# A change to a kernel

A Trainium2 kernel in Tile. Each change is traced through the code before it is run; then its result is given, and at the end why.

## The inputs

From the reference program:

~~~python
D_MODEL = 1024
BATCH = 1
SEQ = 512
DEPTH = 1
N_HEADS = 16
N_KV_HEADS = 2
GROUP = N_HEADS // N_KV_HEADS
HEAD_DIM = 64
WINDOW = 128
BLOCK = 128
ATTN_SCALE = 1.0 / math.sqrt(HEAD_DIM)
NEG_INF = -1e30
POOL_WINDOWS = (2, 4, 8, 16)
N_POOL_GROUPS = len(POOL_WINDOWS)
POOL_GROUP = 128
POOL_W = N_POOL_GROUPS * POOL_GROUP
Q_W = N_HEADS * HEAD_DIM
KV_W = N_KV_HEADS * HEAD_DIM
IN_W = Q_W + 2 * KV_W + POOL_W + 2 * D_MODEL
SPLITS = (Q_W, Q_W + KV_W, Q_W + 2 * KV_W, Q_W + 2 * KV_W + POOL_W, Q_W + 2 * KV_W + POOL_W + D_MODEL)
PEER_HEADS = 8
N_KEYS = 128
N_EXPERTS = N_KEYS * N_KEYS
D_KEY = 256
D_HALF = D_KEY // 2
PEER_TOPK = 16
PEER_CHUNK = 128
EPS = 1e-5
MIX_WIDTH = D_MODEL
ATTN_WIDTH = MIX_WIDTH // 2
ATTN_HEADS = ATTN_WIDTH // HEAD_DIM
SGU_WIDTH = MIX_WIDTH - ATTN_WIDTH
SGU_GROUP_DIM = 64
SGU_GROUPS = SGU_WIDTH // SGU_GROUP_DIM
SGU_CHUNK = 128
DILATED_PATTERNS = ((128, 1), (512, 4), (2048, 16))
BLOCK_Q = 128
ROPE_THETA = 500000.0
def setup_inputs(seed=0):
    out = dict(first_inputs(seed))
    for name, value in second_inputs(seed + 1).items():
        if name != "x":
            out[name + "_2"] = value
    return out
def setup_inputs(seed=0):
    import zlib
    import numpy as np
    out = dict(_drawn_inputs(seed))
    spreads = {}
    factors = {'attn_sinks': 5.386, 'sgu_ln_gain_2': 6.123, 'sgu_ln_bias_2': 33.727}
    for name, (base, spread) in spreads.items():
        noise = np.random.default_rng([zlib.crc32(name.encode()), seed]).standard_normal(out[name].shape)
        drawn = base * np.exp(spread * noise) if base else spread * noise
        out[name] = __import__('jax').numpy.asarray(drawn.astype(out[name].dtype))
    for name, factor in factors.items():
        out[name] = (out[name] * factor).astype(out[name].dtype)
    return out
~~~

## The kernel

This version passes the check below.

~~~python
from contextlib import ExitStack
import numpy as np
import concourse.bass as bass
import concourse.tile as tile
from concourse import mybir
from concourse._compat import with_exitstack
F32 = mybir.dt.float32
F32R = mybir.dt.float32r
BF16 = mybir.dt.bfloat16
I32 = mybir.dt.int32
U32 = mybir.dt.uint32
AF = mybir.ActivationFunctionType
OP = mybir.AluOpType
AX = mybir.AxisListType
PSUM = bass.MemoryType.PSUM
S = 512
D = 1024
NT = S // 128
ND = D // 128
NEG = -1e30
NPARK = 64
INV_FREQ = [1.0, 0.1939227432012558, 0.03760603070259094, 0.007292664609849453,
            0.0014142135623842478, 0.00027424818836152554, 5.3182957344688475e-05, 1.0313385246263351e-05]
TWO_PI = [6.28125, 0.0019378662109375, -2.562999725341797e-06, 3.968374517882012e-09]
PI_LO = 3.1415925
def row_bcast(ap, n):
    return bass.AP(tensor=ap.tensor, offset=ap.offset, ap=[[0, 128], [1, n]])
@with_exitstack
def body(ctx: ExitStack, tc: tile.TileContext, A: dict, out: bass.AP):
    nc = tc.nc
    V, SC, PE, GP, SY = nc.vector, nc.scalar, nc.tensor, nc.gpsimd, nc.sync
    const = ctx.enter_context(tc.tile_pool(name="const", bufs=1, reuse_waits="tile"))
    resid = ctx.enter_context(tc.tile_pool(name="resid", bufs=1, reuse_waits="tile"))
    sm = ctx.enter_context(tc.tile_pool(name="sm", bufs=8, reuse_waits="tile"))
    def cload(name, shape, dt=F32):
        t = const.tile(shape, dt, name="c_" + name)
        SY.dma_start(t, A[name])
        return t
    ident = cload("ident", [128, 128])
    b_in = cload("b_in", [128, 30])
    pool_scale = cload("pool_scale", [128, 4])
    eps = const.tile([128, 2], F32, name="eps")
    V.memset(eps[:, 0:1], 1e-5)
    V.memset(eps[:, 1:2], 1e-6)
    gn = ctx.enter_context(tc.tile_pool(name="gn", bufs=2, reuse_waits="tile"))
    def gain(name):
        g = gn.tile([128, D], F32, name="gain", tag="gain")
        SY.dma_start(g, row_bcast(A[name], D))
        return g
    hres = resid.tile([128, NT, D], F32, name="hres")
    def f(ap):
        return ap.bitcast(F32)
    def rstd_of(ss, n, which):
        sd = sm.tile([128, 1], F32, name="sd")
        SC.activation(sd, ss, AF.Sqrt, bias=eps[:, which:which + 1], scale=1.0 / n)
        r = sm.tile([128, 1], F32, name="rs")
        V.reciprocal(r, sd)
        return r
    def sumsq(junk_pool, x, n):
        junk = junk_pool.tile([128, n], BF16, name="junk", tag="junk", bufs=1)
        ss = sm.tile([128, 1], F32, name="ss")
        SC.activation(junk, x, AF.Square, accum_out=ss)
        return ss
    def split_psum(ps, hi, lo, scale=None):
        if scale is None:
            SC.activation(hi, ps, AF.Copy)
            V.tensor_tensor(lo, ps, f(hi), op=OP.subtract)
        else:
            SC.activation(hi, ps, AF.Copy, scale=scale)
            V.scalar_tensor_tensor(lo, ps, scale, f(hi), op0=OP.mult, op1=OP.subtract)
    wps = []
    def wload(src, shape):
        pool = wps[-1]
        raw = pool.tile(shape, F32, name="wraw", tag="wraw", bufs=3)
        SY.dma_start(raw, src)
        hi = pool.tile(shape, F32R, name="whi", tag="whi")
        SC.activation(hi, raw, AF.Copy)
        lo = pool.tile(shape, F32R, name="wlo", tag="wlo")
        V.tensor_tensor(lo, raw, f(hi), op=OP.subtract)
        return hi, lo
    def mm3(ps, ah, al, bh, bl, start, stop):
        PE.matmul(ps, lhsT=ah, rhs=bh, start=start, stop=False)
        PE.matmul(ps, lhsT=ah, rhs=bl, start=False, stop=False)
        PE.matmul(ps, lhsT=al, rhs=bh, start=False, stop=stop)
    def to_feature(pst, xs_of, hi, lo, nd=ND):
        for t in range(NT):
            xs = xs_of(t)
            sl = slice(t * 128, (t + 1) * 128)
            for c in range(nd // 4):
                ps = pst.tile([128, 4, 128], F32, name="tr", tag="tr")
                for k in range(4):
                    d = 4 * c + k
                    PE.transpose(ps[:, k, :], xs[:, d * 128:(d + 1) * 128], ident)
                split_psum(ps, hi[:, 4 * c:4 * c + 4, sl], lo[:, 4 * c:4 * c + 4, sl])
    def fm_block(ps, wh, wl, xh, xl, nk):
        for k in range(nk):
            mm3(ps, wh[:, k, :], wl[:, k, :], xh[:, k, :], xl[:, k, :], k == 0, k == nk - 1)
    def token_major(pmm, wname, ncol, nk, xh, xl, sink, group=2):
        cols = range(ncol) if isinstance(ncol, int) else ncol
        for c in cols:
            pss = [pmm.tile([128, 512], F32, name="mm", tag="mm") for _ in range(NT)]
            kp0 = 0
            while kp0 < nk // 2:
                kps = range(kp0, min(kp0 + (group if kp0 + group >= nk // 2 else 1), nk // 2))
                ws = {kp: wload(A[wname][c, kp], [128, 2, 512]) for kp in kps}
                for t in range(NT):
                    sl = slice(t * 128, (t + 1) * 128)
                    for kp in kps:
                        wh, wl = ws[kp]
                        for kk in range(2):
                            k = 2 * kp + kk
                            mm3(pss[t], xh[:, k, sl], xl[:, k, sl], wh[:, kk, :], wl[:, kk, :],
                                k == 0, k == nk - 1)
                    if kps[-1] == nk // 2 - 1:
                        sink(c, t, pss[t])
                kp0 = kps[-1] + 1
    with ExitStack() as st:
        wps.append(st.enter_context(tc.tile_pool(name="wpa", bufs=3, reuse_waits="tile")))
        ft = st.enter_context(tc.tile_pool(name="ft", bufs=2, reuse_waits="tile"))
        zq = st.enter_context(tc.tile_pool(name="zq", bufs=1, reuse_waits="tile"))
        pmm = st.enter_context(tc.tile_pool(name="pmm", bufs=4, space=PSUM, reuse_waits="tile"))
        pst = st.enter_context(tc.tile_pool(name="pst", bufs=2, space=PSUM, reuse_waits="tile"))
        psc = st.enter_context(tc.tile_pool(name="psc", bufs=1, space=PSUM, reuse_waits="tile"))
        xh = ft.tile([128, ND, S], F32R, name="xh", tag="fh")
        xl = ft.tile([128, ND, S], F32R, name="xl", tag="fl")
        poh = zq.tile([128, 4, S], F32R, name="poh")
        pol = zq.tile([128, 4, S], F32R, name="pol")
        with ExitStack() as s1:
            wk = s1.enter_context(tc.tile_pool(name="wkn", bufs=2, reuse_waits="tile"))
            g_mix = gain("g_mix")
            def xs_of(t):
                xt = hres[:, t, :]
                SY.dma_start(xt, A["x"][t * 128:(t + 1) * 128, :])
                r = rstd_of(sumsq(wk, xt, D), D, 0)
                xs = wk.tile([128, D], F32, name="xs")
                V.scalar_tensor_tensor(xs, xt, r, g_mix, op0=OP.mult, op1=OP.mult)
                return xs
            to_feature(pst, xs_of, xh, xl)
        def zblock(blk):
            wh, wl = wload(A["w_in"][blk], [128, ND, 128])
            ps = pmm.tile([128, S], F32, name="mm", tag="mm")
            fm_block(ps, wh, wl, xh, xl, ND)
            return ps
        with ExitStack() as s1:
            zp = s1.enter_context(tc.tile_pool(name="zp", bufs=1, reuse_waits="tile"))
            att = s1.enter_context(tc.tile_pool(name="att", bufs=2, reuse_waits="tile"))
            wk = s1.enter_context(tc.tile_pool(name="wkp", bufs=2, reuse_waits="tile"))
            mask = zp.tile([128, 256], F32, name="mask")
            SY.dma_start(mask, A["mask_swa"])
            sink = zp.tile([128, 16], F32, name="sink")
            SY.dma_start(sink, row_bcast(A["attn_sinks"], 16))
            recip = zp.tile([128, 4, 16], F32, name="recip")
            SY.dma_start(recip, A["pool_recip"])
            qT = zp.tile([128, 8, S], F32, name="qT")
            kT = zp.tile([128, S], F32, name="kT")
            vT = zp.tile([128, S], F32, name="vT")
            vtok = zp.tile([128, NT, 128], F32, name="vtok")
            for blk in [8, 9] + list(range(8)):
                ps = zblock(blk)
                b = b_in[:, blk:blk + 1]
                if blk < 8:
                    V.tensor_scalar(qT[:, blk, :], ps, b, 0.125, op0=OP.add, op1=OP.mult)
                else:
                    SC.activation(kT if blk == 8 else vT, ps, AF.Identity, bias=b)
            tps = pst.tile([128, 4, 128], F32, name="tr", tag="tr")
            for i in range(NT):
                PE.transpose(tps[:, i, :], vT[:, i * 128:(i + 1) * 128], ident)
            V.tensor_copy(vtok, tps)
            oh = ft.tile([128, ND, S], F32R, name="oh", tag="fh")
            ol = ft.tile([128, ND, S], F32R, name="ol", tag="fl")
            for i in range(NT):
                nk = 1 if i == 0 else 2
                k0 = (i + 1 - nk) * 128
                o = att.tile([128, D], F32, name="otok", bufs=1)
                for g in range(2):
                    sl = slice(64 * g, 64 * g + 64)
                    mx = sm.tile([128, 8], F32, name="mx")
                    sb = att.tile([128, 8, 256], F32, name="sb")
                    for h in range(8):
                        sp = psc.tile([128, 256], F32, name="sc", tag="sc")
                        PE.matmul(sp[:, :nk * 128], lhsT=qT[sl, h, i * 128:(i + 1) * 128],
                                  rhs=kT[sl, k0:k0 + nk * 128])
                        V.tensor_tensor_reduce(out=sb[:, h, :nk * 128], in0=sp[:, :nk * 128],
                                               in1=mask[:, 256 - nk * 128:], scale=1.0, scalar=-3.0e38,
                                               op0=OP.add, op1=OP.max, accum_out=mx[:, h:h + 1])
                    sk = sink[:, 8 * g:8 * g + 8]
                    m = sm.tile([128, 8], F32, name="m")
                    V.tensor_tensor(m, mx, sk, op=OP.max)
                    es = sm.tile([128, 8], F32, name="es")
                    V.tensor_tensor(es, sk, m, op=OP.subtract)
                    SC.activation(es, es, AF.Exp)
                    nm = sm.tile([128, 8], F32, name="nm")
                    V.tensor_scalar(nm, m, -1.0, None, op0=OP.mult)
                    sums = sm.tile([128, 8], F32, name="sums")
                    for h in range(8):
                        SC.activation(sb[:, h, :nk * 128], sb[:, h, :nk * 128], AF.Exp,
                                      bias=nm[:, h:h + 1], accum_out=sums[:, h:h + 1])
                    V.tensor_tensor(sums, sums, es, op=OP.add)
                    V.reciprocal(sums, sums)
                    po = psc.tile([128, 8, 64], F32, name="pv", tag="pv")
                    for hp in range(4):
                        tp = pst.tile([128, 4, 128], F32, name="tr", tag="tr")
                        pt = att.tile([128, 4, 128], F32, name="pt")
                        n = 0
                        for h in (2 * hp, 2 * hp + 1):
                            for k in range(nk):
                                PE.transpose(tp[:, n, :], sb[:, h, k * 128:(k + 1) * 128], ident)
                                n += 1
                        V.tensor_copy(pt[:, :n, :], tp[:, :n, :])
                        n = 0
                        for h in (2 * hp, 2 * hp + 1):
                            for k in range(nk):
                                PE.matmul(po[:, h, :], lhsT=pt[:, n, :], rhs=vtok[:, i + 1 - nk + k, sl],
                                          start=(k == 0), stop=(k == nk - 1))
                                n += 1
                    V.tensor_tensor(o[:, g * 512:(g + 1) * 512].rearrange("p (h d) -> p h d", h=8), po,
                                    sums[:, :, None].to_broadcast([128, 8, 64]), op=OP.mult)
                for c in range(2):
                    tp = pst.tile([128, 4, 128], F32, name="tr", tag="tr")
                    for k in range(4):
                        PE.transpose(tp[:, k, :], o[:, (4 * c + k) * 128:(4 * c + k + 1) * 128], ident)
                    split_psum(tp, oh[:, 4 * c:4 * c + 4, i * 128:(i + 1) * 128],
                               ol[:, 4 * c:4 * c + 4, i * 128:(i + 1) * 128])
            wgh, wgl = wload(A["w_pool_grp"], [128, 4, 128])
            for j in range(4):
                ps = zblock(10 + j)
                p = wk.tile([128, 16 + S], F32, name="pz")
                V.memset(p[:, :16], 0.0)
                SC.activation(p[:, 16:], ps, AF.Identity, bias=b_in[:, 10 + j:11 + j])
                prev, step = p, 1
                for lv in range(j + 1):
                    nx = wk.tile([128, 16 + S], F32, name="pw")
                    lo_ = 2 * step - 1
                    V.tensor_tensor(nx[:, lo_:], prev[:, lo_:], prev[:, lo_ - step:16 + S - step], op=OP.add)
                    prev, step = nx, 2 * step
                ad = wk.tile([128, S], F32, name="pad", bufs=1)
                V.scalar_tensor_tensor(ad[:, 16:], prev[:, 32:], 1.0 / step, p[:, 32:], op0=OP.mult, op1=OP.subtract)
                V.tensor_tensor(ad[:, :16], prev[:, 16:32], recip[:, j, :], op=OP.mult)
                V.tensor_tensor(ad[:, :16], ad[:, :16], p[:, 16:32], op=OP.subtract)
                ah = wk.tile([128, S], F32R, name="pah", bufs=1)
                al = wk.tile([128, S], F32R, name="pal", bufs=1)
                split_psum(ad, ah, al)
                ps = pmm.tile([128, S], F32, name="mm", tag="mm")
                mm3(ps, wgh[:, j, :], wgl[:, j, :], ah, al, True, True)
                split_psum(ps, poh[:, j, :], pol[:, j, :], pool_scale[:, j:j + 1])
        with ExitStack() as s1:
            mp = s1.enter_context(tc.tile_pool(name="mp", bufs=1, reuse_waits="tile"))
            wk = s1.enter_context(tc.tile_pool(name="wkm", bufs=2, reuse_waits="tile"))
            mh = mp.tile([128, ND, S], F32R, name="mh")
            ml = mp.tile([128, ND, S], F32R, name="ml")
            for c in range(8):
                sg = []
                for w in range(2):
                    ps = zblock(14 + 8 * w + c)
                    s_ = wk.tile([128, S], F32, name=f"sg{w}")
                    SC.activation(s_, ps, AF.Sigmoid, bias=b_in[:, 14 + 8 * w + c:15 + 8 * w + c])
                    sg.append(s_)
                wh, wl = wload(A["w_attn_up"][c], [128, ND, 128])
                ps = pmm.tile([128, S], F32, name="mm", tag="mm")
                fm_block(ps, wh, wl, oh, ol, ND)
                V.tensor_tensor(sg[0], sg[0], ps, op=OP.mult)
                wh, wl = wload(A["w_pool_up"][c], [128, 4, 128])
                ps = pmm.tile([128, S], F32, name="mm", tag="mm")
                fm_block(ps, wh, wl, poh, pol, 4)
                V.tensor_tensor(sg[1], sg[1], ps, op=OP.mult)
                V.tensor_tensor(sg[0], sg[0], sg[1], op=OP.add)
                split_psum(sg[0], mh[:, c, :], ml[:, c, :])
            def to_h(c, t, ps):
                sl = slice(c * 512, (c + 1) * 512)
                V.tensor_tensor(hres[:, t, sl], hres[:, t, sl], ps, op=OP.add)
            token_major(pmm, "w_o", 2, ND, mh, ml, to_h)
    with ExitStack() as st:
        wp = st.enter_context(tc.tile_pool(name="wpb", bufs=4, reuse_waits="tile"))
        wps.append(wp)
        keep = st.enter_context(tc.tile_pool(name="keep", bufs=1, reuse_waits="tile"))
        dram = st.enter_context(tc.tile_pool(name="dram", bufs=1, space=bass.MemoryType.DRAM))
        hp = st.enter_context(tc.tile_pool(name="hp", bufs=3, reuse_waits="tile"))
        gt = st.enter_context(tc.tile_pool(name="gt", bufs=4, reuse_waits="tile"))
        psh = st.enter_context(tc.tile_pool(name="psh", bufs=2, space=PSUM, reuse_waits="tile"))
        TD = S - 128
        TG = 16
        NG = TD // TG
        wdr = dram.tile([NG, 128, 128, TG], F32, name="wdr")
        park = dram.tile([max(NPARK, 1), 128, TD], F32, name="park")
        gff = gain("g_ffn")
        io = keep.tile([128, 128], F32, name="io")
        SY.dma_start(io, row_bcast(A["iota"], 128))
        xtok = keep.tile([128, D], F32, name="xtok")
        ix = keep.tile([128, 128], I32, name="ix")
        gw0 = keep.tile([128, 128], F32, name="gw0")
        xh = keep.tile([128, ND, S], F32R, name="x2h")
        xl = keep.tile([128, ND, S], F32R, name="x2l")
        with ExitStack() as s1:
            wk = s1.enter_context(tc.tile_pool(name="wk2", bufs=2, reuse_waits="tile"))
            pst = s1.enter_context(tc.tile_pool(name="pst2", bufs=2, space=PSUM, reuse_waits="tile"))
            def xs_of(t):
                xt = hres[:, t, :]
                r = rstd_of(sumsq(wk, xt, D), D, 0)
                xs = xtok if t == 0 else wk.tile([128, D], F32, name="xs")
                V.scalar_tensor_tensor(xs, xt, r, gff, op0=OP.mult, op1=OP.mult)
                return xs
            to_feature(pst, xs_of, xh, xl)
        def h_block(n):
            uh, ul = wload(A["u_cols"][n], [128, ND, 128])
            ps = psh.tile([128, TD], F32, name="hps", tag="hps")
            fm_block(ps, uh, ul, xh[:, :, 128:], xl[:, :, 128:], ND)
            hg = hp.tile([128, TD], F32, name="hg", tag="hg")
            SC.activation(hg, ps, AF.Gelu)
            return hg
        def park_blocks():
            for n in range(NPARK):
                SY.dma_start(park[n], h_block(n))
                yield
        def gather_steps():
            a = keep.tile([128, 128], F32, name="ga")
            for h in range(8):
                hs = slice(16 * h, 16 * h + 16)
                for s_ in range(16 * h, 16 * h + 16):
                    u = gt.tile([128, D], F32, name="gu", tag="gu")
                    GP.indirect_dma_start(out=u, out_offset=None, in_=A["u_experts"],
                                          in_offset=bass.IndirectOffsetOnAxis(ap=ix[:, s_:s_ + 1], axis=0))
                    V.tensor_tensor_reduce(out=u, in0=u, in1=xtok, scale=1.0, scalar=0.0,
                                           op0=OP.mult, op1=OP.add, accum_out=a[:, s_:s_ + 1])
                    yield
                SC.activation(a[:, hs], a[:, hs], AF.Gelu)
                V.tensor_tensor(a[:, hs], a[:, hs], gw0[:, hs], op=OP.mult)
                for s_ in range(16 * h, 16 * h + 16):
                    v = gt.tile([128, D], F32, name="gv", tag="gu")
                    GP.indirect_dma_start(out=v, out_offset=None, in_=A["v_experts"],
                                          in_offset=bass.IndirectOffsetOnAxis(ap=ix[:, s_:s_ + 1], axis=0))
                    V.scalar_tensor_tensor(hres[:, 0, :], v, a[:, s_:s_ + 1], hres[:, 0, :],
                                           op0=OP.mult, op1=OP.add)
                    yield
        parks = park_blocks()
        gathers = gather_steps()
        def spread(gen, n):
            for _ in range(n):
                next(gen, None)
        with ExitStack() as s1:
            rt = s1.enter_context(tc.tile_pool(name="rt", bufs=1, reuse_waits="tile"))
            pmm = s1.enter_context(tc.tile_pool(name="pmm2", bufs=2, space=PSUM, reuse_waits="tile"))
            psc = s1.enter_context(tc.tile_pool(name="psc2", bufs=2, space=PSUM, reuse_waits="tile"))
            psw = s1.enter_context(tc.tile_pool(name="psw", bufs=2, space=PSUM, reuse_waits="tile"))
            sv = rt.tile([128, NT, 16, 16], F32, name="sv")
            si = rt.tile([128, NT, 16, 16], U32, name="si")
            def top16(vals, idx, src, work):
                V.max(vals[:, 0:8], src)
                V.max_index(idx[:, 0:8], vals[:, 0:8], src)
                V.match_replace(work, vals[:, 0:8], src, -3.0e38)
                V.max(vals[:, 8:16], work)
                V.max_index(idx[:, 8:16], vals[:, 8:16], work)
            for hp_ in range(16):
                wh, wl = wload(A["w_query"][hp_], [128, ND, 128])
                ps = pmm.tile([128, S], F32, name="mm", tag="mm")
                fm_block(ps, wh, wl, xh, xl, ND)
                q2 = rt.tile([128, S], F32, name="q2", bufs=2)
                SC.activation(q2, ps, AF.Copy)
                sk = rt.tile([128, 128], F32, name="sk", bufs=2)
                SY.dma_start(sk, A["sub_keys"][hp_])
                ps = psc.tile([128, NT, 128], F32, name="sc", tag="sc")
                for t in range(NT):
                    PE.matmul(ps[:, t, :], lhsT=q2[:, t * 128:(t + 1) * 128], rhs=sk)
                sc = rt.tile([128, NT, 128], F32, name="rsc", bufs=3)
                SC.activation(sc, ps, AF.Copy)
                for t in range(NT):
                    tmp = rt.tile([128, 128], F32, name="rtmp", bufs=2)
                    top16(sv[:, t, hp_, :], si[:, t, hp_, :], sc[:, t, :], tmp)
            for t in range(NT):
                spread(parks, 2)
                sif = rt.tile([128, 16, 16], F32, name="sif", bufs=2)
                V.tensor_copy(sif, si[:, t])
                fv = rt.tile([128, 8, 16], F32, name="fv", bufs=2)
                fi = rt.tile([128, 8, 16], U32, name="fi", bufs=2)
                for h in range(8):
                    cand = rt.tile([128, 16, 16], F32, name="cand", bufs=2)
                    V.tensor_tensor(cand, sv[:, t, 2 * h, :, None].to_broadcast([128, 16, 16]),
                                    sv[:, t, 2 * h + 1, None, :].to_broadcast([128, 16, 16]), op=OP.add)
                    ctmp = rt.tile([128, 256], F32, name="ctmp", bufs=2)
                    top16(fv[:, h, :], fi[:, h, :], cand.rearrange("p a b -> p (a b)"), ctmp)
                spread(parks, 2)
                sel = []
                for w in range(2):
                    ab = rt.tile([128, 128], U32, name=f"ab{w}")
                    fif = fi.rearrange("p h s -> p (h s)")
                    if w == 0:
                        V.tensor_scalar(ab, fif, 4, None, op0=OP.logical_shift_right)
                    else:
                        V.tensor_scalar(ab, fif, 15, None, op0=OP.bitwise_and)
                    abf = rt.tile([128, 128], F32, name=f"abf{w}")
                    V.tensor_copy(abf, ab)
                    eq = rt.tile([128, 8, 16, 16], F32, name="eq")
                    eqf = eq.rearrange("p h s a -> p (h s) a")
                    V.tensor_tensor(eqf, abf[:, :, None].to_broadcast([128, 128, 16]),
                                    io[:, None, 0:16].to_broadcast([128, 128, 16]), op=OP.is_equal)
                    src = sif.rearrange("p (h w) a -> p h w a", w=2)[:, :, w, None, :].to_broadcast([128, 8, 16, 16])
                    V.tensor_tensor(eq, eq, src, op=OP.mult)
                    sl_ = rt.tile([128, 128], F32, name=f"sel{w}")
                    V.tensor_reduce(sl_, eqf, axis=AX.X, op=OP.add)
                    sel.append(sl_)
                gw = gw0 if t == 0 else rt.tile([128, 128], F32, name="gw")
                g3 = gw.rearrange("p (h s) -> p h s", h=8)
                V.tensor_tensor(g3, fv, fv[:, :, 0:1].to_broadcast([128, 8, 16]), op=OP.subtract)
                SC.activation(gw, gw, AF.Exp)
                gs = sm.tile([128, 8], F32, name="gs")
                V.tensor_reduce(gs, g3, axis=AX.X, op=OP.add)
                V.reciprocal(gs, gs)
                V.tensor_tensor(g3, g3, gs[:, :, None].to_broadcast([128, 8, 16]), op=OP.mult)
                if t == 0:
                    ixf = rt.tile([128, 128], F32, name="ixf")
                    V.scalar_tensor_tensor(ixf, sel[0], 128.0, sel[1], op0=OP.mult, op1=OP.add)
                    V.tensor_copy(ix, ixf)
                    continue
                tp = psw.tile([128, 4, 128], F32, name="wps", tag="wps")
                for k, y in enumerate((sel[0], sel[1], gw)):
                    PE.transpose(tp[:, k, :], y, ident)
                sT = rt.tile([128, 3, 128], F32, name="sT", bufs=2)
                SC.activation(sT, tp[:, 0:3, :], AF.Copy)
                nT = rt.tile([128, 3, 128], F32, name="nT", bufs=2)
                SC.activation(nT, tp[:, 0:3, :], AF.Copy, scale=-1.0)
                for q in range(128 // TG):
                    stg = rt.tile([128, 128, TG], F32, name="stg", bufs=2)
                    for c in range(TG // 8):
                        t8 = q * TG + 8 * c
                        oj = rt.tile([128, 8, 128], F32, name="oj", bufs=2)
                        V.tensor_tensor(oj, io[:, None, :].to_broadcast([128, 8, 128]),
                                        sT[:, 1, t8:t8 + 8, None].to_broadcast([128, 8, 128]), op=OP.is_equal)
                        for e in range(2):
                            ps = psw.tile([128, 4, 128], F32, name="wps", tag="wps")
                            for k in range(4):
                                tok = t8 + 4 * e + k
                                og = rt.tile([128, 128], F32, name="og", bufs=4)
                                if k < 2:
                                    V.tensor_scalar(og, io, sT[:, 0, tok:tok + 1], sT[:, 2, tok:tok + 1],
                                                    op0=OP.is_equal, op1=OP.mult)
                                else:
                                    SC.activation(og, io, AF.Abs, bias=nT[:, 0, tok:tok + 1])
                                    SC.activation(og, og, AF.Relu, scale=nT[:, 2, tok:tok + 1],
                                                  bias=sT[:, 2, tok:tok + 1])
                                PE.matmul(ps[:, k, :], lhsT=oj[:, 4 * e + k, :], rhs=og)
                            o = 8 * c + 4 * e
                            SC.activation(stg[:, :, o:o + 4].rearrange("p i t -> p t i"), ps, AF.Copy)
                    SY.dma_start(wdr[(t - 1) * (128 // TG) + q], stg)
                    spread(parks, 2)
        spread(parks, NPARK)
        dn = st.enter_context(tc.tile_pool(name="dn", bufs=2, reuse_waits="tile"))
        wd = st.enter_context(tc.tile_pool(name="wd", bufs=3, reuse_waits="tile"))
        psa = st.enter_context(tc.tile_pool(name="psa", bufs=1, space=PSUM, reuse_waits="tile"))
        acc = [[psa.tile([128, 512], F32, name=f"acc{t}{c}") for c in range(2)] for t in range(3)]
        raws, spl, hgs, hws, wts = {}, {}, {}, {}, {}
        def dload(kind, n):
            if n >= 128:
                return
            if kind == "u":
                if n < NPARK:
                    hg = hp.tile([128, TD], F32, name="hg", tag="hg")
                    SY.dma_start(hg, park[n])
                    hgs[n] = hg
                    return
                pool, src = wp, A["u_cols"][n].rearrange("p k j -> p (k j)")
            else:
                pool, src = wd, A["v_experts"][n * 128:(n + 1) * 128, :]
            raw = pool.tile([128, D], F32, name="wraw", tag="wraw", bufs=3)
            SY.dma_start(raw, src)
            raws[kind, n] = raw
        def dsplit(kind, n):
            if n >= 128 or (kind == "u" and n < NPARK):
                return
            pool = wp if kind == "u" else wd
            raw = raws.pop((kind, n))
            hi = pool.tile([128, D], F32R, name="whi", tag="whi")
            SC.activation(hi, raw, AF.Copy)
            lo = pool.tile([128, D], F32R, name="wlo", tag="wlo")
            V.tensor_tensor(lo, raw, f(hi), op=OP.subtract)
            spl[kind, n] = hi, lo
        def wtile(g):
            if g < 16:
                wt = dn.tile([128, NG, 8, TG], F32, name="wt")
                SY.dma_start(wt, wdr[:, :, 8 * g:8 * g + 8, :].rearrange("g j i t -> j g i t"))
                wts[g] = wt
        def h_stage(n):
            if n >= 128:
                return
            if n >= NPARK:
                uh, ul = [y.rearrange("p (k j) -> p k j", k=ND) for y in spl.pop(("u", n))]
                ps = psh.tile([128, TD], F32, name="hps", tag="hps")
                fm_block(ps, uh, ul, xh[:, :, 128:], xl[:, :, 128:], ND)
                hg = hp.tile([128, TD], F32, name="hg", tag="hg")
                SC.activation(hg, ps, AF.Gelu)
            else:
                hg = hgs.pop(n)
            hw = dn.tile([128, TD], F32, name="hw")
            V.tensor_tensor(hw.rearrange("p (g t) -> p g t", g=NG), hg.rearrange("p (g t) -> p g t", g=NG),
                            wts[n // 8][:, :, n % 8, :], op=OP.mult)
            hh = dn.tile([128, TD], F32R, name="hh")
            hl = dn.tile([128, TD], F32R, name="hl")
            split_psum(hw, hh, hl)
            hws[n] = hh, hl
        def v_stage(n):
            hh, hl = hws.pop(n)
            vh, vl = spl.pop(("v", n))
            for t in range(3):
                sl = slice(t * 128, (t + 1) * 128)
                for c in range(2):
                    cs = slice(c * 512, (c + 1) * 512)
                    mm3(acc[t][c], hh[:, sl], hl[:, sl], vh[:, cs], vl[:, cs], n == 0, n == 127)
        with tc.manual_schedule():
            wtile(0)
            for m in range(3):
                dload("u", m)
                dload("v", m)
            for m in range(2):
                dsplit("u", m)
                dsplit("v", m)
            dsplit("u", 2)
            h_stage(0)
            done = 0
            for n in range(128):
                if n % 8 == 0:
                    wtile(n // 8 + 1)
                dload("u", n + 4 if n >= 0 else 0)
                if n == 0:
                    dload("u", 3)
                dload("v", n + 3)
                dsplit("u", n + 3)
                dsplit("v", n + 2)
                want = int((n + 1) * 1.5) if n < NPARK else int(NPARK * 1.5 + (n + 1 - NPARK) * 2.5)
                spread(gathers, (want - done) // 2)
                h_stage(n + 1)
                v_stage(n)
                spread(gathers, want - done - (want - done) // 2)
                done = want
            spread(gathers, 256)
        for t in range(3):
            for c in range(2):
                cs = slice(c * 512, (c + 1) * 512)
                V.tensor_tensor(hres[:, t + 1, cs], hres[:, t + 1, cs], acc[t][c], op=OP.add)
    with ExitStack() as st:
        wps.append(st.enter_context(tc.tile_pool(name="wpc", bufs=4, reuse_waits="tile")))
        def xs_norm(t, g):
            xt = hres[:, t, :]
            r = rstd_of(sumsq(wk, xt, D), D, 1)
            xs = wk.tile([128, D], F32, name="xs")
            V.scalar_tensor_tensor(xs, xt, r, g, op0=OP.mult, op1=OP.mult)
            return xs
        with ExitStack() as s2:
            wk = s2.enter_context(tc.tile_pool(name="wk3", bufs=2, reuse_waits="tile"))
            ft = s2.enter_context(tc.tile_pool(name="ft3", bufs=1, reuse_waits="tile"))
            tk = s2.enter_context(tc.tile_pool(name="tk3", bufs=1, reuse_waits="tile"))
            s3 = s2.enter_context(ExitStack())
            att = s3.enter_context(tc.tile_pool(name="att3", bufs=2, reuse_waits="tile"))
            pmm = s2.enter_context(tc.tile_pool(name="pmm3", bufs=4, space=PSUM, reuse_waits="tile"))
            pst = s2.enter_context(tc.tile_pool(name="pst3", bufs=2, space=PSUM, reuse_waits="tile"))
            psc = s2.enter_context(tc.tile_pool(name="psc3", bufs=1, space=PSUM, reuse_waits="tile"))
            mask = tk.tile([128, 512], F32, name="mask_d")
            SY.dma_start(mask, A["mask_dil"])
            lng = tk.tile([128, 512], F32, name="lng")
            SY.dma_start(lng, row_bcast(A["sgu_g"], 512))
            lnb = tk.tile([128, 512], F32, name="lnb")
            SY.dma_start(lnb, row_bcast(A["sgu_b"], 512))
            wsT = tk.tile([128, 8, 128], F32, name="wsT")
            SY.dma_start(wsT, A["w_sp"])
            GP.affine_select(out=wsT, in_=wsT, pattern=[[0, 8], [1, 128]], compare_op=OP.is_ge, fill=0.0,
                             base=0, channel_multiplier=-1)
            bsp = tk.tile([128, 8], F32, name="bsp")
            SY.dma_start(bsp, A["b_sp"])
            pos_i = tk.tile([128, NT], I32, name="pos_i")
            SY.dma_start(pos_i, A["positions"])
            pos = tk.tile([128, NT], F32, name="pos")
            V.tensor_copy(pos, pos_i)
            ang = tk.tile([128, NT, 8], F32, name="ang")
            for j in range(8):
                V.tensor_scalar(ang[:, :, j], pos, INV_FREQ[j], None, op0=OP.mult)
            kk = tk.tile([128, NT, 8], F32, name="kk")
            V.tensor_scalar(kk, ang, 1.0 / (2 * np.pi), None, op0=OP.mult)
            V.tensor_scalar(kk, kk, 12582912.0, None, op0=OP.add)
            V.tensor_scalar(kk, kk, -12582912.0, None, op0=OP.add)
            for c_ in TWO_PI:
                V.scalar_tensor_tensor(ang, kk, -c_, ang, op0=OP.mult, op1=OP.add)
            V.tensor_scalar(ang, ang, PI_LO, -PI_LO, op0=OP.min, op1=OP.max)
            sin = tk.tile([128, NT, 1, 8], F32, name="sin")
            cos = tk.tile([128, NT, 1, 8], F32, name="cos")
            SC.activation(sin[:, :, 0, :], ang, AF.Sin)
            an = tk.tile([128, NT, 8], F32, name="an")
            V.tensor_scalar(an, ang, -1.0, None, op0=OP.mult)
            V.tensor_tensor(ang, ang, an, op=OP.max)
            V.tensor_scalar(ang, ang, -1.0, float(np.pi / 2), op0=OP.mult, op1=OP.add)
            SC.activation(cos[:, :, 0, :], ang, AF.Sin)
            xh = ft.tile([128, ND, S], F32R, name="x3h", tag="xh")
            xl = ft.tile([128, ND, S], F32R, name="x3l", tag="xl")
            gfin = gain("ln_final_g")
            gpre = gain("g_pre2")
            def xs_final(t):
                xt = hres[:, t, :]
                r = rstd_of(sumsq(wk, xt, D), D, 0)
                V.scalar_tensor_tensor(xt, xt, r, gfin, op0=OP.mult, op1=OP.mult)
                return xs_norm(t, gpre)
            to_feature(pst, xs_final, xh, xl)
            qk_T = [tk.tile([128, 4, S], F32, name=f"qkT{w}") for w in range(2)]
            va = tk.tile([128, NT, 512], F32, name="va")
            gu = tk.tile([128, NT, 512], F32, name="gu")
            gv = tk.tile([128, NT, 512], F32, name="gv")
            def proj(c, t, ps):
                if c < 2:
                    q = wk.tile([128, 8, 64], F32, name="qtok")
                    SC.activation(q, ps.rearrange("p (h d) -> p h d", h=8), AF.Copy,
                                  scale=0.125 if c == 0 else 1.0)
                    x1, x2 = q[:, :, 0:8], q[:, :, 8:16]
                    cb = cos[:, t].to_broadcast([128, 8, 8])
                    sb_ = sin[:, t].to_broadcast([128, 8, 8])
                    r1 = wk.tile([128, 8, 8], F32, name="r1")
                    r2 = wk.tile([128, 8, 8], F32, name="r2")
                    r3 = wk.tile([128, 8, 8], F32, name="r3")
                    r4 = wk.tile([128, 8, 8], F32, name="r4")
                    V.tensor_tensor(r1, x1, cb, op=OP.mult)
                    V.tensor_tensor(r2, x2, sb_, op=OP.mult)
                    V.tensor_tensor(r3, x2, cb, op=OP.mult)
                    V.tensor_tensor(r4, x1, sb_, op=OP.mult)
                    V.tensor_tensor(x1, r1, r2, op=OP.subtract)
                    V.tensor_tensor(x2, r3, r4, op=OP.add)
                    tp = pst.tile([128, 4, 128], F32, name="tr", tag="tr")
                    qf = q.rearrange("p h d -> p (h d)")
                    for k in range(4):
                        PE.transpose(tp[:, k, :], qf[:, k * 128:(k + 1) * 128], ident)
                    V.tensor_copy(qk_T[c][:, :, t * 128:(t + 1) * 128], tp)
                elif c == 2:
                    SC.activation(va[:, t, :], ps, AF.Copy)
                elif c == 3:
                    SC.activation(gu[:, t, :], ps, AF.Gelu)
                else:
                    y = gv[:, t, :]
                    SC.activation(y, ps, AF.Gelu)
                    st_ = sm.tile([128, 6], F32, name="bst")
                    V.bn_stats(st_, y)
                    ag = sm.tile([128, 2], F32, name="bag")
                    V.bn_aggr(ag, st_)
                    r = rstd_of(ag[:, 1:2], 1, 0)
                    V.tensor_scalar(y, y, ag[:, 0:1], r, op0=OP.subtract, op1=OP.mult)
                    V.tensor_tensor(y, y, lng, op=OP.mult)
                    V.tensor_tensor(y, y, lnb, op=OP.add)
            token_major(pmm, "w_in_2", 5, ND, xh, xl, proj)
            for g in range(8):
                ps = pmm.tile([128, NT, 64], F32, name="mm", tag="mm")
                sl = slice(64 * g, 64 * g + 64)
                PE.matmul(ps, lhsT=wsT[:, g, :], rhs=gv[:, :, sl])
                V.scalar_tensor_tensor(gu[:, :, sl], ps, bsp[:, g:g + 1], gu[:, :, sl], op0=OP.add, op1=OP.mult)
            ch = ft.tile([128, ND, S], F32R, name="ch", tag="xh")
            cl = ft.tile([128, ND, S], F32R, name="cl", tag="xl")
            gcat = gain("g_cat2")
            def cat_rows(t):
                xs = wk.tile([128, D], F32, name="xs")
                o = att.tile([128, 512], F32, name="otok")
                nk = t + 1
                N = nk * 128
                sb = att.tile([128, 8, 512], F32, name="sb", bufs=1)
                mx = sm.tile([128, 8], F32, name="mx")
                for h in range(8):
                    sl = slice(64 * (h % 2), 64 * (h % 2) + 64)
                    sp = psc.tile([128, 512], F32, name="sc", tag="sc")
                    PE.matmul(sp[:, :N], lhsT=qk_T[0][sl, h // 2, t * 128:(t + 1) * 128], rhs=qk_T[1][sl, h // 2, :N])
                    V.tensor_tensor_reduce(out=sb[:, h, :N], in0=sp[:, :N], in1=mask[:, 512 - N:], scale=1.0,
                                           scalar=-3.0e38, op0=OP.add, op1=OP.max, accum_out=mx[:, h:h + 1])
                nm = sm.tile([128, 8], F32, name="nm")
                V.tensor_scalar(nm, mx, -1.0, None, op0=OP.mult)
                sums = sm.tile([128, 8], F32, name="sums")
                for h in range(8):
                    SC.activation(sb[:, h, :N], sb[:, h, :N], AF.Exp, bias=nm[:, h:h + 1],
                                  accum_out=sums[:, h:h + 1])
                V.reciprocal(sums, sums)
                po = psc.tile([128, 8, 64], F32, name="pv", tag="pv")
                for h in range(8):
                    tp = pst.tile([128, 4, 128], F32, name="tr", tag="tr")
                    for k in range(nk):
                        PE.transpose(tp[:, k, :], sb[:, h, k * 128:(k + 1) * 128], ident)
                    pt = att.tile([128, 4, 128], F32, name="pt")
                    V.tensor_copy(pt[:, :nk, :], tp[:, :nk, :])
                    for k in range(nk):
                        PE.matmul(po[:, h, :], lhsT=pt[:, k, :], rhs=va[:, k, h * 64:(h + 1) * 64],
                                  start=(k == 0), stop=(k == nk - 1))
                V.tensor_tensor(o.rearrange("p (h d) -> p h d", h=8), po,
                                sums[:, :, None].to_broadcast([128, 8, 64]), op=OP.mult)
                for y, c in ((o, 0), (gu[:, t, :], 512)):
                    r = rstd_of(sumsq(wk, y, 512), 512, 1)
                    V.scalar_tensor_tensor(xs[:, c:c + 512], y, r, gcat[:, c:c + 512], op0=OP.mult, op1=OP.mult)
                return xs
            to_feature(pst, cat_rows, ch, cl)
            s3.close()
            gpm = gain("post_mix")
            yp = s2.enter_context(tc.tile_pool(name="yp", bufs=1, reuse_waits="tile"))
            yt = yp.tile([128, NT, D], F32, name="yt")
            def to_y(c, t, ps):
                SC.activation(yt[:, t, c * 512:(c + 1) * 512], ps, AF.Copy)
                if c == 1:
                    r = rstd_of(sumsq(wk, yt[:, t, :], D), D, 1)
                    V.scalar_tensor_tensor(yt[:, t, :], yt[:, t, :], r, gpm, op0=OP.mult, op1=OP.mult)
                    V.tensor_tensor(hres[:, t, :], hres[:, t, :], yt[:, t, :], op=OP.add)
            token_major(pmm, "w_out_2", 2, ND, ch, cl, to_y)
        with ExitStack() as s2:
            wk = s2.enter_context(tc.tile_pool(name="wk4", bufs=2, reuse_waits="tile"))
            ft = s2.enter_context(tc.tile_pool(name="ft4", bufs=1, reuse_waits="tile"))
            pmm = s2.enter_context(tc.tile_pool(name="pmm4", bufs=6, space=PSUM, reuse_waits="tile"))
            pst = s2.enter_context(tc.tile_pool(name="pst4", bufs=2, space=PSUM, reuse_waits="tile"))
            xh = ft.tile([128, ND, S], F32R, name="x4h", tag="x4h")
            xl = ft.tile([128, ND, S], F32R, name="x4l")
            gpre = gain("g_pf2")
            to_feature(pst, lambda t: xs_norm(t, gpre), xh, xl)
            gpf = gain("post_ffn")
            fh = ft.tile([128, 22, S], F32R, name="fh")
            fl = ft.tile([128, 22, S], F32R, name="fl")
            for c in range(22):
                wh, wl = wload(A["w_gate"][c], [128, ND, 128])
                ps = pmm.tile([128, S], F32, name="mm", tag="mm")
                fm_block(ps, wh, wl, xh, xl, ND)
                sg = wk.tile([128, S], F32, name="sg")
                SC.activation(sg, ps, AF.Silu)
                wh, wl = wload(A["w_up"][c], [128, ND, 128])
                ps = pmm.tile([128, S], F32, name="mm", tag="mm")
                fm_block(ps, wh, wl, xh, xl, ND)
                V.tensor_tensor(sg, sg, ps, op=OP.mult)
                split_psum(sg, fh[:, c, :], fl[:, c, :])
            yf = ft.tile([128, NT, D], F32, name="yf", tag="x4h")
            def to_f(c, t, ps):
                SC.activation(yf[:, t, c * 512:(c + 1) * 512], ps, AF.Copy)
                if c == 1:
                    r = rstd_of(sumsq(wk, yf[:, t, :], D), D, 1)
                    V.scalar_tensor_tensor(yf[:, t, :], yf[:, t, :], r, gpf, op0=OP.mult, op1=OP.mult)
                    V.tensor_tensor(yf[:, t, :], yf[:, t, :], hres[:, t, :], op=OP.add)
                    SY.dma_start(out[t * 128:(t + 1) * 128, :], yf[:, t, :])
            token_major(pmm, "w_down", 2, 22, fh, fl, to_f)
def _cols(w):
    k, n = w.shape
    return np.ascontiguousarray(w.reshape(k // 128, 128, n // 128, 128).transpose(2, 1, 0, 3))
def _rows(w):
    k, n = w.shape
    return np.ascontiguousarray(w.reshape(k // 256, 2, 128, n // 512, 512).transpose(3, 0, 2, 1, 4))
def _part(v):
    return np.ascontiguousarray(v.reshape(-1, 128).T)
def prepare(I):
    I = {k: np.asarray(v) for k, v in I.items()}
    A = {}
    A["x"] = I["x"].reshape(S, D)
    qperm = np.concatenate([np.concatenate([np.arange(64) + 64 * b, np.arange(64) + 64 * (b + 8)]) for b in range(8)])
    perm = np.concatenate([qperm, np.arange(1024, 3840)])
    A["w_in"] = _cols(I["w_in"][0][:, perm])
    A["b_in"] = _part(I["b_in"][0][perm])
    A["g_mix"] = I["ln_mix_g"][0]
    A["g_ffn"] = I["ln_ffn_g"][0]
    A["g_pre2"] = I["pre_mix_norm_2"][0]
    A["g_cat2"] = np.concatenate([I["attn_out_norm_2"][0], I["sgu_out_norm_2"][0]])
    A["g_pf2"] = I["pre_ffn_norm_2"][0]
    A["pool_scale"] = _part(I["pool_scale"][0])
    A["attn_sinks"] = I["attn_sinks"][0]
    A["w_attn_up"] = _cols(I["w_attn_up"][0])
    A["w_pool_grp"] = np.ascontiguousarray(I["w_pool_grp"][0].transpose(1, 0, 2))
    A["w_pool_up"] = _cols(I["w_pool_up"][0])
    A["w_o"] = _rows(I["w_o"][0])
    A["w_query"] = _cols(I["w_query"][0])
    A["sub_keys"] = I["sub_keys"][0].reshape(16, 128, 128).transpose(0, 2, 1)
    A["u_experts"] = I["u_experts"][0]
    A["u_cols"] = I["u_experts"][0].reshape(128, 128, ND, 128).transpose(0, 3, 2, 1)
    A["v_experts"] = I["v_experts"][0]
    A["ln_final_g"] = I["ln_final_g"]
    A["positions"] = _part(I["positions_2"][0])
    A["w_in_2"] = _rows(I["w_in_2"][0])
    A["sgu_g"] = I["sgu_ln_gain_2"][0]
    A["sgu_b"] = I["sgu_ln_bias_2"][0]
    A["w_sp"] = np.ascontiguousarray(I["sgu_w_spatial_2"][0].transpose(2, 0, 1))
    A["b_sp"] = np.ascontiguousarray(I["sgu_b_spatial_2"][0].T)
    A["w_out_2"] = _rows(I["w_out_2"][0])
    A["post_mix"] = I["post_mix_norm_2"][0]
    A["w_gate"] = _cols(I["w_gate_2"][0])
    A["w_up"] = _cols(I["w_up_2"][0])
    A["w_down"] = _rows(I["w_down_2"][0])
    A["post_ffn"] = I["post_ffn_norm_2"][0]
    A["ident"] = np.eye(128, dtype=np.float32)
    rel = np.arange(128)[:, None] - (np.arange(256)[None, :] - 128)
    A["mask_swa"] = np.where((rel >= 0) & (rel < 128), 0.0, NEG).astype(np.float32)
    dist = np.arange(128)[:, None] + 384 - np.arange(512)[None, :]
    mult = (((dist >= 0) & (dist <= 128)).astype(int) + ((dist >= 0) & (dist % 4 == 0))
            + ((dist >= 0) & (dist % 16 == 0)))
    A["mask_dil"] = np.where(mult > 0, np.log(np.maximum(mult, 1)), NEG).astype(np.float32)
    t1 = np.arange(1, 17)
    A["pool_recip"] = np.broadcast_to(np.stack([1.0 / np.minimum(t1, w) for w in (2, 4, 8, 16)])[None],
                                      (128, 4, 16)).astype(np.float32)
    A["iota"] = np.arange(128, dtype=np.float32)
    return {k: np.ascontiguousarray(v) for k, v in A.items()}
def kernel(**inputs):
    import concourse.bacc as _bacc
    from concourse.bass_utils import run_bass_kernel_spmd as _run
    nc = _bacc.Bacc("TRN2", target_bir_lowering=False, num_devices=1)
    arrays, aps = {}, {}
    for name, a in prepare(inputs).items():
        arrays[f"in_{name}_dram"] = a
        aps[name] = nc.dram_tensor(f"in_{name}_dram", a.shape, mybir.dt.from_np(a.dtype), kind="ExternalInput").ap()
    out = nc.dram_tensor("out_0_dram", (S, D), F32, kind="ExternalOutput").ap()
    with tile.TileContext(nc) as tc:
        body(tc, aps, out)
    r = _run(nc, [arrays], core_ids=[0])
    return r.results[0]["out_0_dram"].reshape(1, S, D)
~~~

## The check

Each version is built for the chip and then run in the instruction-level simulator with its race detector on. The run must end, and the outputs must be finite and agree with the reference within bounds. A version can fail by a data race, a semaphore race, a deadlock, NaN or inf, wrong values, a read of memory that it has not written, or a refusal by the build. The simulator fills memory that was never written with NaN and refuses most reads of bytes that still belong to an earlier tile. Tile gives a tile its slot at its first write; tiles of one tag take their slots in the order in which the code first writes them, while other ready work may be reordered; a deadlock over slots is found when the kernel is built.

## Change 1, to the kernel above

~~~diff
--- before.py
+++ after.py
@@ -118,7 +118,7 @@
         wps.append(st.enter_context(tc.tile_pool(name="wpa", bufs=3, reuse_waits="tile")))
         ft = st.enter_context(tc.tile_pool(name="ft", bufs=2, reuse_waits="tile"))
         zq = st.enter_context(tc.tile_pool(name="zq", bufs=1, reuse_waits="tile"))
-        pmm = st.enter_context(tc.tile_pool(name="pmm", bufs=4, space=PSUM, reuse_waits="tile"))
+        pmm = st.enter_context(tc.tile_pool(name="pmm", bufs=3, space=PSUM, reuse_waits="tile"))
         pst = st.enter_context(tc.tile_pool(name="pst", bufs=2, space=PSUM, reuse_waits="tile"))
         psc = st.enter_context(tc.tile_pool(name="psc", bufs=1, space=PSUM, reuse_waits="tile"))
         xh = ft.tile([128, ND, S], F32R, name="xh", tag="fh")
@@ -177,7 +177,7 @@
                     mx = sm.tile([128, 8], F32, name="mx")
                     sb = att.tile([128, 8, 256], F32, name="sb")
                     for h in range(8):
-                        sp = psc.tile([128, 256], F32, name="sc", tag="sc")
+                        sp = psc.tile([128, 256], F32, name="sc", tag="sc", bufs=2)
                         PE.matmul(sp[:, :nk * 128], lhsT=qT[sl, h, i * 128:(i + 1) * 128],
                                   rhs=kT[sl, k0:k0 + nk * 128])
                         V.tensor_tensor_reduce(out=sb[:, h, :nk * 128], in0=sp[:, :nk * 128],
@@ -274,7 +274,7 @@
         wps.append(wp)
         keep = st.enter_context(tc.tile_pool(name="keep", bufs=1, reuse_waits="tile"))
         dram = st.enter_context(tc.tile_pool(name="dram", bufs=1, space=bass.MemoryType.DRAM))
-        hp = st.enter_context(tc.tile_pool(name="hp", bufs=3, reuse_waits="tile"))
+        hp = st.enter_context(tc.tile_pool(name="hp", bufs=4, reuse_waits="tile"))
         gt = st.enter_context(tc.tile_pool(name="gt", bufs=4, reuse_waits="tile"))
         psh = st.enter_context(tc.tile_pool(name="psh", bufs=2, space=PSUM, reuse_waits="tile"))
         TD = S - 128
@@ -429,7 +429,7 @@
                             for k in range(4):
                                 tok = t8 + 4 * e + k
                                 og = rt.tile([128, 128], F32, name="og", bufs=4)
-                                if k < 2:
+                                if k < 3:
                                     V.tensor_scalar(og, io, sT[:, 0, tok:tok + 1], sT[:, 2, tok:tok + 1],
                                                     op0=OP.is_equal, op1=OP.mult)
                                 else:
@@ -511,19 +511,16 @@
             for m in range(2):
                 dsplit("u", m)
                 dsplit("v", m)
-            dsplit("u", 2)
             h_stage(0)
             done = 0
             for n in range(128):
                 if n % 8 == 0:
                     wtile(n // 8 + 1)
-                dload("u", n + 4 if n >= 0 else 0)
-                if n == 0:
-                    dload("u", 3)
                 dload("v", n + 3)
-                dsplit("u", n + 3)
+                dload("u", n + 3)
+                dsplit("u", n + 2)
                 dsplit("v", n + 2)
-                want = int((n + 1) * 1.5) if n < NPARK else int(NPARK * 1.5 + (n + 1 - NPARK) * 2.5)
+                want = int((n + 1) * 1.25) if n < NPARK else int(NPARK * 1.25 + (n + 1 - NPARK) * 2.75)
                 spread(gathers, (want - done) // 2)
                 h_stage(n + 1)
                 v_stage(n)
@@ -548,7 +545,7 @@
             tk = s2.enter_context(tc.tile_pool(name="tk3", bufs=1, reuse_waits="tile"))
             s3 = s2.enter_context(ExitStack())
             att = s3.enter_context(tc.tile_pool(name="att3", bufs=2, reuse_waits="tile"))
-            pmm = s2.enter_context(tc.tile_pool(name="pmm3", bufs=4, space=PSUM, reuse_waits="tile"))
+            pmm = s2.enter_context(tc.tile_pool(name="pmm3", bufs=3, space=PSUM, reuse_waits="tile"))
             pst = s2.enter_context(tc.tile_pool(name="pst3", bufs=2, space=PSUM, reuse_waits="tile"))
             psc = s2.enter_context(tc.tile_pool(name="psc3", bufs=1, space=PSUM, reuse_waits="tile"))
             mask = tk.tile([128, 512], F32, name="mask_d")
@@ -655,7 +652,7 @@
                 mx = sm.tile([128, 8], F32, name="mx")
                 for h in range(8):
                     sl = slice(64 * (h % 2), 64 * (h % 2) + 64)
-                    sp = psc.tile([128, 512], F32, name="sc", tag="sc")
+                    sp = psc.tile([128, 512], F32, name="sc", tag="sc", bufs=2)
                     PE.matmul(sp[:, :N], lhsT=qk_T[0][sl, h // 2, t * 128:(t + 1) * 128], rhs=qk_T[1][sl, h // 2, :N])
                     V.tensor_tensor_reduce(out=sb[:, h, :N], in0=sp[:, :N], in1=mask[:, 512 - N:], scale=1.0,
                                            scalar=-3.0e38, op0=OP.add, op1=OP.max, accum_out=mx[:, h:h + 1])
~~~

### Trace

1. The diff, hunk by hunk.
 - `pmm` goes from 4 to 3 PSUM slots. Its tag `mm` serves `zblock`, the `w_pool_grp` product, the up-projections and `token_major(... "w_o" ...)`.
 - Tag `sc` in `psc` gets `bufs=2`.
 - `hp` goes from 3 to 4 slots of `[128, 384]` F32.
 - `k < 3` moves one `og` of each four to `V.tensor_scalar`.
 - In the manual schedule, u loads and splits come one trip later, and the pacing of `want` changes.
 - `pmm3` goes from 4 to 3; tag `sc` in `psc3` gets `bufs=2`.

2. PSUM space. First phase: `mm` 3 + `tr` 2 + `sc` 2 + `pv` 1 = 8 banks. Third phase: 3 + 2 + 2 + 1 = 8. The Trainium skill's PSUM page gives 8 banks per partition, so both fill it exactly.

3. Is the second `sc` slot ordered? Each `sp` is written by one matmul and read by one `tensor_tensor_reduce`. At h=2 the tile reuses the slot of h=0, whose only reader is that reduce. Each tile has its own bank, so a matmul into one never meets the Vector read of the other. This closes.

4. SBUF space for `hp`, in bytes per partition.
 - Outer pools: const about 672, `gn` 8192, `hres` 16384, `sm` 11 names × 8 × 32 = 2816; together 28064.
 - `wpb`: (3+4+4) × 4096 = 45056.
 - `keep`: 4 × 512 for `io`, `ix`, `gw0`, `ga`, plus 4096 and 2 × 16384 = 38912.
 - `hp`: 4 × 1536 = 6144. `gt`: 16384. Running sum 134560.
 - `rt`: `sv`+`si` 8192, `q2` 4096, `sk` 1024, `rsc` 6144, `rtmp` 1024, `sif` 2048, `fv`+`fi` 2048, `cand`+`ctmp` 4096, `ab`+`abf` 2048, `eq` 8192, `sel` 1024, `gw`+`ixf` 1024, `sT`+`nT` 6144, `stg` 16384, `oj` 8192, `og` 2048 = 73728.
 - Total 208288, against about 208 KiB. It fits by 4704. The later `dn` + `wd` need 33792 + 36864 = 70656, less than `rt`.

5. `k < 3`. For k=2, `og = (io == sT0) * sT2` replaces `relu(sT2 - sT2*|io - sT0|)`. Indices are integers and the weight is positive, so both give the weight at the match and 0 elsewhere. Both pointer scalars are F32 SBUF columns. `nT` is still read at k=3. Nothing is left unwritten.

6. The manual schedule, u side. The prologue loads u0..u2 from `park` into three `hg` slots, and `h_stage(0)` pops 0. At n=0, u3 takes the fourth slot and `h_stage(1)` pops 1. At n=60, u63 is loaded. At n=61, `dload("u", 64)` writes a raw; at n=62, `dsplit("u", 64)` pops it; at n=63, `h_stage(64)` pops the split. At n=124, u127 is loaded, split at 125 and used at 126. No key is missing, and the removed `dsplit("u", 2)` was a return because 2 < `NPARK`.

7. The v side: raws 0..2 fill three slots, and splits of 0 and 1 precede the load of 3 at n=0. At n, raws n+2 and n+3 are live; splits n, n+1, n+2 fill the three `wd` slots, and n-1 was consumed by `v_stage(n-1)`. Pacing: at n=127, `want` = 80 + 64 × 2.75 = 256, exactly the 8 × 32 gather steps, and each group's order inside the generator is unchanged. This hunk closes.

8. `pmm` with three slots in `zblock` and the mixing loop: each `ps` is filled by one `fm_block` and drained by its own ScalarE or Vector read before the slot is needed again. Three suffice there.

9. `token_major(pmm, "w_o", 2, ND, mh, ml, to_h)`: `pss = [... for _ in range(NT)]` names four `mm` tiles. With nk=8, nk//2=4, group=2: kp0=0 gives 0+2 >= 4 false, so kps=[0]; kp0=1 gives false, so [1]; kp0=2 gives true, so [2,3]. Only the last group calls `sink`.

10. Slots by hand for c=0. At kp=0, `pss[0]`, `pss[1]`, `pss[2]` are first written and take the three slots. `pss[3]`'s first write needs one of them back. The earliest release is `pss[0]`'s, after `to_h` reads it, which follows its k=7 matmul with weights of kp=3.

11. Can PE reordering rescue this? Suppose the blocked t=3 matmuls are passed over and the t=0..2 matmuls of kp=1 and kp=2 run first. The weights come from `wps[-1]`, which is `wpa` with `bufs=3`, and tags `whi` and `wlo` have no override. kp=0's pair stays live, because its t=3 matmuls have not run. The same holds for kp=1 and kp=2. Those three pairs occupy all three slots of each tag.

12. The cycle then closes. The kp=3 `whi` needs the slot of kp=0, 1 or 2; each needs its t=3 matmuls; those need `pss[3]` to have a slot; that needs `pss[0]`, `pss[1]` or `pss[2]` to be finished; each of those needs its kp=3 matmuls, which read the kp=3 `whi`. If the blocked matmul is not passed over, the stop comes sooner: `pss[0]`'s kp=1 matmuls sit behind it. No order of ready work escapes. With four slots, `pss[3]` starts at kp=0 and the kp=0 weights free up, which is what the old count supplied.

13. `pmm3` also has three slots against four `pss`. There `wpc` has `bufs=4`, so the four weight pairs of c=0 can all be resident and the t=0 chain might finish if the scheduler passes the blocked matmul. That depends on reordering across the block, and the verdict does not need it. `w_down` runs on `pmm4` with six slots, untouched.

14. Weighing: space and bank counts fit, so no refusal for space is expected first. The schedule, `hp`, `sc` and `og` edits hold by steps 3 to 7. The `w_o` projection has a slot cycle on every schedule, at which instruction scheduling should stop while the kernel is built. The forecast is a deadlock over the `mm` and `whi`/`wlo` slots.

Verdict before the run: it deadlocks (chance of passing: 3 in 100).

### Result

The version deadlocked.

~~~text
DeadlockException: Deadlock detected!
Tile gain_15627 (needed by I-15628, InstDMACopy from kernel.py::48) is waiting for a slot of tag 'gain' (without tag= or offset=, a tile's tag is its name) of pool 'gn' (bufs=2); all of that tag's slots are held by gain_15625, gain_2776.
Tile whi_2565 (needed by I-2566, InstActivation from kernel.py::77) is waiting for a slot of tag 'whi' (without tag= or offset=, a tile's tag is its name) of pool 'wpa' (bufs=3); all of that tag's slots are held by whi_2499, whi_2529, whi_2559.
Tile mm_2496 (needed by I-2521, InstMatmult from kernel.py::82) is waiting for a slot of tag 'mm' (without tag= or offset=, a tile's tag is its name) of pool 'pmm' (bufs=3); all of that tag's slots are held by mm_2493, mm_2494, mm_2495.
Tile wraw_2685 (needed by I-2686, InstDMACopy from kernel.py::75) is waiting for a slot of tag 'wraw' (without tag= or offset=, a tile's tag is its name) of pool 'wpa' (bufs=3); all of that tag's slots are held by wraw_2563, wraw_2625, wraw_2655.
If the tiles on a line above must be live at the same time, raise bufs= for their tag or give some of them another tag.
  line 792, in kernel: with tile.TileContext(nc) as tc:
~~~

## Trying a fix

Steps 9 to 12 found it: `mm_2496` is `pss[3]`, kept out by `mm_2493` to `mm_2495`; `whi_2565` is the kp=3 weight, behind `whi_2499`, `whi_2529`, `whi_2559`. A fourth accumulator bank is needed; `sc`, idle during projections, has one. `pmm3` needs the same.

~~~diff
--- before.py
+++ after.py
@@ -96,8 +96,12 @@
         for k in range(nk):
             mm3(ps, wh[:, k, :], wl[:, k, :], xh[:, k, :], xl[:, k, :], k == 0, k == nk - 1)
-    def token_major(pmm, wname, ncol, nk, xh, xl, sink, group=2):
+    def token_major(pmm, wname, ncol, nk, xh, xl, sink, group=2, spare=None):
         cols = range(ncol) if isinstance(ncol, int) else ncol
         for c in cols:
-            pss = [pmm.tile([128, 512], F32, name="mm", tag="mm") for _ in range(NT)]
+            pss = [pmm.tile([128, 512], F32, name="mm", tag="mm") for _ in range(NT - 1)]
+            if spare is None:
+                pss.append(pmm.tile([128, 512], F32, name="mm", tag="mm"))
+            else:
+                pss.append(spare.tile([128, 512], F32, name="sc", tag="sc", bufs=2))
             kp0 = 0
             while kp0 < nk // 2:
@@ -269,5 +273,5 @@
                 sl = slice(c * 512, (c + 1) * 512)
                 V.tensor_tensor(hres[:, t, sl], hres[:, t, sl], ps, op=OP.add)
-            token_major(pmm, "w_o", 2, ND, mh, ml, to_h)
+            token_major(pmm, "w_o", 2, ND, mh, ml, to_h, spare=psc)
     with ExitStack() as st:
         wp = st.enter_context(tc.tile_pool(name="wpb", bufs=4, reuse_waits="tile"))
@@ -635,5 +639,5 @@
                     V.tensor_tensor(y, y, lng, op=OP.mult)
                     V.tensor_tensor(y, y, lnb, op=OP.add)
-            token_major(pmm, "w_in_2", 5, ND, xh, xl, proj)
+            token_major(pmm, "w_in_2", 5, ND, xh, xl, proj, spare=psc)
             for g in range(8):
                 ps = pmm.tile([128, NT, 64], F32, name="mm", tag="mm")
@@ -691,5 +695,5 @@
                     V.scalar_tensor_tensor(yt[:, t, :], yt[:, t, :], r, gpm, op0=OP.mult, op1=OP.mult)
                     V.tensor_tensor(hres[:, t, :], hres[:, t, :], yt[:, t, :], op=OP.add)
-            token_major(pmm, "w_out_2", 2, ND, ch, cl, to_y)
+            token_major(pmm, "w_out_2", 2, ND, ch, cl, to_y, spare=psc)
         with ExitStack() as s2:
             wk = s2.enter_context(tc.tile_pool(name="wk4", bufs=2, reuse_waits="tile"))
~~~

Three `mm` slots and one `sc` slot let all four token blocks start at kp=0, so each weight pair is released and kp=3 can load. Both phases stay at eight banks: each `sc` slot is already a whole bank. The new risks are the 256- and 512-column tiles sharing `sc` in the first phase, and a later fault that the deadlock hid; the schedule and space counts of steps 4, 6 and 7 make that less likely. Chance of passing: 90 in 100.

The patched version passed the check.

The run confirms that all four accumulators now get slots and that the later phases pass; the patched version was not run on a chip. The patch cures the fault: each accumulator has its own bank, and every line of the change stays. The t = 3 tiles and the scores now share the two `sc` slots. "`pmm3` needs the same" is not proven: step 13 left it open, and no run tested it alone.

## Why change 1 failed

Tiles of one tag that must be live together need a slot each, and a tile's slot comes back only after its last use; the rule follows from the loop's counts and the message. Before the change, `bufs=4` on `pmm` equalled `NT`, so the t = 3 accumulator started at kp = 0. Its matmuls, the last readers of each weight pair, then freed `whi` and `wlo`.

On a chip. The build stops while the instructions are being ordered, so no program exists and nothing reaches a chip.

The trace in hindsight. The forecast was right, by the right cause. Steps 9 to 12 decided it, and the message shows the predicted state. It does not show whether the blocked t = 3 matmuls were passed over, as step 11 supposed: the `whi` tiles are written by ScalarE, which needs no matmul to fill three free slots. Step 4 is false in "const about 672": with the 32-byte padding it applies to `sm`, const is 512 + 128 + 32 + 32 = 704, so the total is 208320 and "fits by 4704" should be about 4,500. The conclusion that it fits stands. Step 13 left `pmm3` open, resting on scheduler reordering. The message does not name `pmm3`, so three slots alone there were not run to a finding; the patched version keeps three and takes the fourth accumulator from `sc`. The schedule, `hp`, `sc` and `og` edits of steps 3 to 7 stand in the patched version, which passed.

To carry over. When a pool loses a slot, count the tiles of each tag that one loop keeps open at once. If one of them must wait for a slot, check whether the tiles held until it has run, here the weights, leave slots for what the earlier ones still need to finish.
